# A change to a kernel

A Trainium2 kernel in raw Bass. Each change is traced through the code before it is run; then its result is given, and at the end why.

## The inputs

From the reference program:

~~~python
D_MODEL = 1024
BATCH = 1
SEQ = 256
DEPTH = 2
N_A_LAYERS = (DEPTH + 1) // 2
N_B_LAYERS = DEPTH // 2
DIFF_HEAD_DIM = 64
DIFF_V_DIM = 2 * DIFF_HEAD_DIM
DIFF_HEADS = D_MODEL // DIFF_V_DIM
MOBA_HEAD_DIM = 64
MOBA_HEADS = D_MODEL // MOBA_HEAD_DIM
MOBA_BLOCK = 256
MOBA_TOPK = 3
D_FF = 4 * D_MODEL
REL_BUCKETS = 32
REL_MAX_DIST = 128
REL_HEADS = 2 * DIFF_HEADS
Q_BLOCK = 128
DEEPNORM_ALPHA = (2 * DEPTH) ** 0.25
DEEPNORM_BETA = (8 * DEPTH) ** -0.25
LN_EPS = 1e-5
DEPTH_2 = 1
RET_HEADS = 4
RET_DK = 256
RET_DV = 256
RET_CHUNK = 128
MLA_HEADS = 8
MLA_NOPE = 128
MLA_ROPE = 64
MLA_V = 128
MLA_Q_LORA = 384
MLA_KV_LORA = 256
ATTN_BLOCK = 128
ROPE_THETA = 10000.0
N_GROUPS = 4
EXPERTS_PER_GROUP = 8
TOP_K = 2
D_EXPERT = 256
EPS = 1e-6
RET_QK_W = RET_HEADS * RET_DK
RET_V_W = RET_HEADS * RET_DV
MLA_V_W = MLA_HEADS * MLA_V
SPLITS = [RET_QK_W, RET_QK_W, RET_V_W, RET_V_W, MLA_Q_LORA, MLA_KV_LORA, MLA_ROPE, D_MODEL, D_MODEL]
IN_W = sum(SPLITS)
def setup_inputs(seed=0):
    out = dict(first_inputs(seed))
    for name, value in second_inputs(seed + 1).items():
        if name != "x":
            out[name + "_2"] = value
    return out
def setup_inputs(seed=0):
    import zlib
    import numpy as np
    out = dict(_drawn_inputs(seed))
    spreads = {}
    factors = {'lam_a': 8.0,
     'subln_a': 7.066,
     'b_ada_2': 2.784,
     'norm1_2': 6.261,
     'norm2_2': 4.839,
     'q_norm_2': 8.0,
     'kv_norm_2': 8.0,
     'b_grp_2': 6.046,
     'b_exp_2': 5.93,
     'final_norm_2': 2.834}
    for name, (base, spread) in spreads.items():
        noise = np.random.default_rng([zlib.crc32(name.encode()), seed]).standard_normal(out[name].shape)
        drawn = base * np.exp(spread * noise) if base else spread * noise
        out[name] = __import__('jax').numpy.asarray(drawn.astype(out[name].dtype))
    for name, factor in factors.items():
        out[name] = (out[name] * factor).astype(out[name].dtype)
    return out
~~~

## The kernel

This version passes the check below. Parts that the changes do not touch are left out, as marked.

~~~python
import math
from contextlib import ExitStack
import numpy as np
import concourse.bass as bass
from concourse import mybir
D = 1024
KT = D // 128
SEQ = 256
QT = SEQ // 128
D_FF = 4096
PAIRS = D_FF // 256
RING = 4
HALF = 1024
HIGHS = 4
RUN = 32
GROUPS = 128 // RUN
COPIES = GROUPS + RUN - 1
LOWS = 4
# ... lines 19 to 26 left out
MLA_SCALE = (128 + 64) ** -0.5
# ... lines 28 to 47 left out
B_ATT = [0, 48]
# ... lines 49 to 55 left out
B_GM = 123
B_RO = 127
# ... lines 58 to 66 stand in the diff
    return b % RING
def split_index(b):
    return b if b < B_UQ else b - 3
def half_index(b, k):
    return 2 * split_index(b) + k
# ... lines 72 to 75 left out
def program(nc, A):
# ... lines 77 to 79 left out
    with ctx:
# ... lines 81 to 94 left out
        o_tm = sb("o_tm", [128, QT, D])
        big = sb("big", [128, 6144])
# ... lines 97 to 108 left out
        lam_rows = stage[:, 0, 512:768]
# ... lines 110 to 117 left out
        head_ms = sb("head_ms", [128, QT, 8])
# ... lines 119 to 122 left out
        def con(name, rows=128):
            if name in LATE_AT:
                a, b = LATE_AT[name]
                if name == "mask":
                    return late_mask
                return stage[:, :, :].rearrange("p a b -> p (a b)")[:, a:b]
            a, b = CONST_AT[name]
            return consts[0:rows, a:b]
# ... lines 131 to 137 stand in the diff
        x_f = scr[:, 1, 0:1024].rearrange("p (b c n) -> p b c n", b=2, c=4)
        qn_t = big[:, 0:2048].rearrange("p (h t) -> p h t", h=8)
        kn_t = big[:, 2048:4096].rearrange("p (h t) -> p h t", h=8)
        v_mla = big[:, 4096:6144].rearrange("p (q n) -> p q n", q=2)
        ukv = (v_tm[:, :, :].rearrange("p q n -> p (q n)"), big[:, 4096:6144])
        rg = big[:, 0:2048].rearrange("p (q n) -> p q n", q=2)
# ... lines 144 to 187 left out
        def halves_of_tiles():
            return [(slice(4 * half, 4 * half + 4), slice(q * 128, (q + 1) * 128)) for q in range(QT)
# ... lines 190 to 197 stand in the diff
        up_bank, turn_bank, y_bank = pp[:, 0, :], pp[:, 1, :], (tp[:, 0, :], tp[:, 1, :])
        gather_bank = (turn_bank, y_bank[0], y_bank[1], turn_bank)
        def sem(name):
            return ctx.enter_context(nc.semaphore(name))
        w_full = [sem(f"w_full{i}") for i in range(RING)]
        e_full = [sem(f"e_full{i}") for i in range(12)]
        ada_full = [sem(f"ada_full{i}") for i in range(2)]
# ... lines 205 to 212 stand in the diff
            mla_merged wo_done out_stored out_ready
            r_stat r_rstd r_out lg_ready lg_copied lg_max lg_exp lg_m2 lg_e2 mask_ready pos_ready trips_ready
            sel_ready gsel_ready xe_ready xe_done e_used silu_done hid_done turn_ready turned_done y0_ready y0_done y1_done y0_low y1_low gate_done
            sums_ready final_chain
            """.split()}
# ... lines 218 to 222 left out
        def raw_half(b, k):
            s = ring[:, slot_of(b), :]
            if B_C <= b < B_RQK:
                return s[:, 704 * k:704 * k + 704]
            if is_cols(b):
                return s.rearrange("p (k n) -> p k n", k=8)[:, :, 128 * k:128 * k + 128]
            return s[:, HALF * k:HALF * k + HALF]
# ... lines 230 to 237 left out
        def high_half(b, k):
            return w_hi[:, half_index(b, k) % HIGHS, :]
        def low_half(b, k):
            return w_lo[:, half_index(b, k) % LOWS, :]
        def shaped(dst, raw):
            if len(raw.shape) == 3:
                return dst.rearrange("p (k n) -> p k n", k=raw.shape[1])
            return dst[:, 0:raw.shape[1]]
        @block.sync
        def _(sp):
# ... lines 248 to 257 left out
            def cols(a, n):
# ... lines 259 to 312 left out
            parts = [(w, 2 * pair + e) for pair in range(2) for w in (w1, w3, w2) for e in range(2)]
# ... lines 314 to 341 left out
        def _(pool):
# ... lines 343 to 356 left out
            pool.dma_start(lam_rows, bass.AP(A["lam_a"].tensor, 0, [[0, 128], [1, 256]])).then_inc(S["lam_in"], 16)
            pool.wait_ge(S["bias_copied"], 1)
            pool.dma_start(A["bias_dram"], bias_rows.unsqueeze(1).to_broadcast([16, COPIES, 512]))\
                .then_inc(S["bias_dram"], 16)
            pool.dma_start(brow[0:1, 0:4], A["b_grp_2"]).then_inc(S["small_in"], 16)
            pool.dma_start(brow[0:1, 4:36], A["b_exp_2"]).then_inc(S["small_in"], 16)
            link(pool.memset(mod[:, :], 0.0))
# ... lines 364 to 374 stand in the diff
                    if i >= 2:
                        pool.wait_ge(S["ada_step"], i - 1)
                    pool.dma_start(stage[:, i % 2, :], A["w_ada_2"][0, k * 128:(k + 1) * 128, j * 1024:(j + 1) * 1024])\
                        .then_inc(ada_full[i % 2], 16)
            def rows(src_g, src_b, i):
                pool.dma_start(rows_g, bass.AP(src_g.tensor, i * 1024, [[0, 128], [1, 1024]]))\
# ... lines 381 to 386 stand in the diff
            fetch(0, 26)
            pool.wait_ge(S["h_done"], 2)
            rows(A["ln1_g"], A["ln1_b"], 1)
            pool.wait_ge(S["h_done"], 3)
# ... lines 391 to 397 left out
            pool.wait_ge(S["o_done"], 20)
# ... lines 399 to 409 left out
            pool.wait_ge(S["half_used"], half_index(B_WO + 3, 1) + 1)
            link(pool.tensor_copy(place_t, turned[:, 0:256]))
            pool.tensor_copy(y_lo[:, 0, :], turned).then_inc(S["y0_low"], 1)
            pool.tensor_copy(y_lo[:, 1, :], turned).then_inc(S["y1_low"], 1)
# ... lines 414 to 424 stand in the diff
            def tile_to_feature_major(src, q):
                for half in range(2):
                    transposes([(128 * j, src[:, q, (4 * half + j) * 128:(4 * half + j + 1) * 128])
                                for j in range(4)])
            def to_feature_major(src):
# ... lines 430 to 436 stand in the diff
                    transposed()
                else:
                    inputs[0] += 4
                    pe.wait_ge(S["x_split"], inputs[0])
            def columns_to_feature_major(src, g):
                transposes([(256 * k + 128 * q, src[:, q, 256 * g + 128 * k:256 * g + 128 * k + 128])
# ... lines 443 to 447 left out
            def half_ready(b, k):
                pe.wait_ge(S["lo_ready"], half_index(b, k) + 1)
# ... lines 450 to 453 left out
            def arrive(b):
                pe.wait_ge(w_full[slot_of(b)], 16 * (b // RING + 1))
            def tokens_out(b, freed=None, by_tile=False, before=lambda i, j: None, cuts=(0, 512, 1024)):
# ... lines 457 to 474 left out
                if by_tile:
# ... lines 476 to 481 left out
                    for j in range(4):
                        last = part(3, j, 1)
                        if j % 2 == 1:
                            last.then_inc(S["half_used"], 1)
            def features_out(b, bank, before=lambda j: None):
                for j in range(4):
# ... lines 488 to 496 left out
                    if k == 1:
                        last.then_inc(S["half_used"], 1)
            def scores(n, c):
                pe.wait_ge(S["q_done"], n // 2 + 1)
                pe.wait_ge(S["k_done"], n // 2 + 1)
                if c == 7:
                    pe.wait_ge(S["nmax_ready"], n)
                elif 2 <= c < 6:
                    pe.wait_ge(S["o_done"], n - 1)
                for m in range(2):
                    p = slice(64 * m, 64 * m + 64)
                    bank = head_bank(c, m)
                    pe.matmul(bank[:, 0:128], q_t[p, c, 0:128], k_t[p, c, 0:128], start=True, stop=True)
                    last = pe.matmul(bank[:, 128:384], q_t[p, c, 128:256], k_t[p, c, :], start=True, stop=True)
                last.then_inc(S["sc_ready"], 1)
            turned_at = {}
            def att_turn(layer, n, c):
# ... lines 514 to 522 stand in the diff
                    pe.wait_ge(S["o_done"], n)
                maps = (0,) if layer == 0 else (0, 1)
                pe.wait_ge(S["v_done"], layer + 1)
                for m in maps:
                    w = 128 if layer == 0 else 64
                    cols = slice(128 * c + w * m, 128 * c + w * m + w)
                    for q in range(QT):
                        out = head_bank(c, q)[:, 384 + w * m:384 + w * m + w]
                        for kb in range(q + 1):
                            j = 0 if q == 0 else 1 + kb
                            last = pe.matmul(out, prob_t[:, c % 2, m, 128 * j:128 * j + 128], v_tm[:, kb, cols],
                                             start=(kb == 0), stop=(kb == q))
                last.then_inc(S["o_ready"], 1)
            def attention(layer):
                b = B_ATT[layer]
                def vectors(i, j):
                    if layer == 0 and (i, j) == (3, 0):
                        pe.wait_ge(S["vec_in"], 16 * len(VEC))
                        pe.transpose(pp[:, 1, 0:128], vec_rows[:, :], ident).then_inc(S["vec_mm"], 1)
                tokens_out(b, before=vectors)
                pe.wait_ge(S["bias_copied"], 1)
                def queries(i, before=lambda j: None):
                    if layer + i:
                        pe.wait_ge(S["q_done"], 4 * layer + i)
                    features_out(b + 4 + 2 * i, pp[:, 0, :], before=before)
                def keys(i, before=lambda j: None):
                    if layer + i:
                        pe.wait_ge(S["k_done"], 4 * layer + i)
# ... lines 551 to 573 left out
                def heads(g, count):
                    if layer == 0:
                        pe.wait_ge(S["o_scaled"], count)
                    pe.wait_ge(S["o_done"], n + 2 * g + 2)
                    columns_to_feature_major(o_tm, g)
                def out_block(i, tiles, before=lambda j: None):
                    for j in range(4):
                        k, half = divmod(j, 2)
                        before(j)
                        if half == 0:
                            half_ready(b + 12 + i, k)
                        for q in tiles:
                            last = product(acc[:, 2 * q + half, :], x_parts(2 * i + k, slice(q * 128, (q + 1) * 128)),
                                           w_parts(b + 12 + i, k, slice(512 * half, 512 * half + 512)),
                                           start=(i == 0 and k == 0), stop=(i == 3 and k == 1))
                        if half == 1 and 1 in tiles:
                            last.then_inc(S["half_used"], 1)
                    return last
                heads(0, 1)
# ... lines 593 to 615 stand in the diff
            def norm_transposes(i):
                for q in range(QT):
                    pe.wait_ge(S["ln_out"], QT * i + q + 1)
                    for half in range(2):
                        transposes([(128 * j, o_tm[:, q, (4 * half + j) * 128:(4 * half + j + 1) * 128])
                                    for j in range(4)])
                input_split()
            def mlp(layer):
                b = B_MLP[layer]
                def up(v):
                    j = PAIRS * layer + v
                    if v >= 2:
                        pe.wait_ge(S["relu_done"], j - 1)
# ... lines 629 to 635 left out
                def down(v):
                    pe.wait_ge(S["hid_ready"], PAIRS * layer + v + 1)
                    for j in range(4):
# ... lines 639 to 642 left out
                        if j % 2 == 1:
                            last.then_inc(S["half_used"], 1)
# ... lines 645 to 805 left out
            for h in range(4):
                pe.wait_ge(S["st_ready"], h + 1)
                cols = slice(256 * h, 256 * h + 256)
# ... lines 809 to 940 left out
        def _(act):
            groups = [0]
            def copied(dsts, scales=None, shifts=None):
                g = groups[0]
                groups[0] += 1
                act.wait_ge(S["tp_ready"], g + 1)
                off = 0
                for i, dst in enumerate(dsts):
                    n = dst.shape[1] if len(dst.shape) == 2 else dst.shape[1] * dst.shape[2]
                    src = tp[:, g % 2, off:off + n]
                    if len(dst.shape) == 3:
                        src = src.rearrange("p (a b) -> p a b", a=dst.shape[1])
# ... lines 953 to 959 left out
                last.then_inc(S["tp_done"], 1)
            def to_feature_major(dst, scale=None, shift=None, fast=True):
                for q in range(QT):
                    for half in range(2):
                        fs = range(4 * half, 4 * half + 4)
                        if scale is None:
                            copied([dst[:, 4 * half:4 * half + 4, q * 128:(q + 1) * 128]])
                        else:
                            copied([dst[:, f, q * 128:(q + 1) * 128] for f in fs], [scale(f) for f in fs],
# ... lines 969 to 976 stand in the diff
                    plain[0] += 1
                    act.wait_ge(S["tp_ready"], g + 1)
                    dst = x_hi[(slice(None),) + place]
                    src = tp[:, g % 2, :].rearrange("p (a b) -> p a b", a=dst.shape[1])
                    if scale is None:
                        last = act.activation(dst, src, ACT.Copy)
                    else:
                        last = act.activation(dst, src, ACT.Identity, scale=scale)
                    last.then_inc(S["xh_ready"], 1)
            def to_input(scale, shift, halves=(0, 1)):
                for half in halves:
                    n = inputs[0]
                    inputs[0] += 1
                    assert groups[0] == SHIFTED_AT[n // 4] + n % 4
                    if n >= 2:
# ... lines 992 to 1015 stand in the diff
                    for q in range(QT):
                        cols = slice(0, 128) if q == 0 else slice(128, 384)
                        last = act.activation(prob[:, b, m, cols], prob[:, b, m, cols], ACT.Exp,
                                              bias=nmax[:, b, 2 * q + m:2 * q + m + 1],
                                              accum_out=esum[:, b, 2 * q + m:2 * q + m + 1])
                last.then_inc(S["exp_done"], 1)
            def attention(layer):
                b = B_ATT[layer]
                high(b + 2, n=2)
                if layer == 0:
                    act.wait_ge(S["vec_mm"], 1)
                    act.activation(vec[:, :], pp[:, 1, 0:128], ACT.Copy).then_inc(S["vec_done"], 1)
# ... lines 1028 to 1030 left out
                act.activation(v_tm[:, 1, :], acc[:, 2:4, :].rearrange("p a b -> p (a b)"), ACT.Copy)\
                    .then_inc(S["v_done"], 1)
# ... lines 1033 to 1039 left out
                def queries(i):
                    used(b + 4 + 2 * i)
                    act.activation(q_t[:, 2 * i:2 * i + 2, :].rearrange("p a b -> p (a b)"), pp[:, 0, :], ACT.Copy)\
                        .then_inc(S["q_done"], 1)
                def weights_turned(c):
                    for m in range(1 if layer == 0 else 2):
                        copied([prob_t[:, c % 2, m, :]])
# ... lines 1047 to 1058 stand in the diff
                def heads_root(first, last, count):
                    if layer == 0:
                        act.wait_ge(S["osq_ready"], count)
                        act.activation(head_rstd[:, :, first:last], head_ms[:, :, first:last], ACT.Sqrt)\
                            .then_inc(S["osq_rstd"], 1)
                scale = lam_s[:, 1:2] if layer == 0 else None
# ... lines 1065 to 1075 stand in the diff
                    exps(n + 2 * i - 1, 1)
# ... lines 1077 to 1098 stand in the diff
                act.wait_ge(S["ln_stat"], QT * i + q + 1)
                act.activation(rstd[:, q:q + 1], sr[:, q:q + 1], ACT.Sqrt).then_inc(S["ln_rstd"], 1)
# ... lines 1101 to 1110 left out
            def mlp(layer):
                b = B_MLP[layer]
                for v in range(PAIRS):
                    j = PAIRS * layer + v
                    used(b + max(2 * v - 1, 0))
                    if j >= 2:
                        act.wait_ge(S["hid_ready"], j - 1)
                    act.activation(relu[:, v % 2, :], pp[:, v % 2, :], ACT.Relu).then_inc(S["relu_done"], 1)
# ... lines 1119 to 1235 left out
            for q in range(QT):
                last = act.activation(route[:, q, 40:44], route[:, q, 0:4], ACT.Exp, bias=route[:, q, 36:37],
                                      accum_out=route[:, q, 37:38])
# ... lines 1239 to 1251 left out
            with act.Fori(0, steps) as i:
                for pair in range(2):
# ... lines 1254 to 1260 left out
                    act.activation(turned, turn_bank, ACT.Copy).then_inc(S["turned_done"], 1)
# ... lines 1262 to 1279 left out
        def _(dve):
# ... lines 1281 to 1288 left out
            def used(b):
                dve.wait_ge(S["half_used"], half_index(b, 1) + 1)
# ... lines 1291 to 1298 stand in the diff
                    hi, lo = x_hi[(slice(None),) + place], x_lo[(slice(None),) + place]
                    src = tp[:, g % 2, :].rearrange("p (a b) -> p a b", a=hi.shape[1])
                    if scale is None:
# ... lines 1302 to 1328 stand in the diff
                    if i == 0:
                        dve.wait_ge(S["c_silu"], 1)
                        dve.wait_ge(S["badd_in"], 16)
                    dve.wait_ge(ada_full[i % 2], 16 * (i // 2 + 1))
                    if i >= 6:
                        dve.wait_ge(S["ada_step"], i - 5)
# ... lines 1335 to 1342 stand in the diff
                lam_init = 0.8 - 0.6 * math.exp(-0.3 * 0)
# ... lines 1344 to 1356 stand in the diff
                dve.tensor_scalar(nmax[:, b, :], nmax[:, b, :], -1.0, None, ALU.mult).then_inc(S["nmax_ready"], 1)
            def attention(layer):
                bl = B_ATT[layer]
                def keys(i):
                    used(bl + 5 + 2 * i)
# ... lines 1362 to 1369 stand in the diff
                    if layer == 1:
                        dve.reciprocal(rsum[:, b, :], esum[:, b, :]).then_inc(S["attw_ready"], 1)
# ... lines 1372 to 1377 left out
                    for q in range(QT):
                        cols = slice(0, 128) if q == 0 else slice(128, 384)
# ... lines 1380 to 1382 left out
                    for q in range(QT):
                        cols = slice(0, 128) if q == 0 else slice(128, 384)
# ... lines 1385 to 1387 left out
                    last.then_inc(S["attw_ready"], 1)
                def out(c):
                    if layer == 0:
                        return
                    b = c % 2
                    dve.wait_ge(S["o_ready"], 8 + c + 1)
                    for q in range(QT):
                        for m in range(2):
                            at = 128 * c + 64 * m
                            last = dve.tensor_scalar(o_tm[:, q, at:at + 64],
                                                     head_bank(c, q)[:, 384 + 64 * m:448 + 64 * m],
                                                     rsum[:, b, 2 * q + m:2 * q + m + 1], None, ALU.mult)
                    last.then_inc(S["o_done"], 1)
                low(bl + 2, n=3)
                if layer == 0:
# ... lines 1403 to 1405 left out
                    dve.tensor_reduce(lam_s[:, 0:2], lam_t[:, :, :], AX.X, ALU.add).then_inc(S["lam_ready"], 1)
                else:
                    gain_rows(2)
                low(bl + 5)
                if layer == 0:
                    mixing()
                low(bl + 6)
                keys(0)
# ... lines 1414 to 1420 stand in the diff
                def heads_scale(first, last, count):
                    if layer == 0:
                        dve.wait_ge(S["osq_rstd"], count)
                        for q in range(QT):
                            o3 = o_tm[:, q, 128 * first:128 * last].rearrange("p (h d) -> p h d", d=128)
                            r = head_rstd[:, q, first:last].unsqueeze(2).to_broadcast([128, last - first, 128])
                            ins = dve.tensor_tensor(o3, o3, r, ALU.mult)
                        ins.then_inc(S["o_scaled"], 1)
# ... lines 1429 to 1440 stand in the diff
                    if i == 3:
                        heads_scale(0, 4, 1)
                    keys(i)
                    if i < 3:
# ... lines 1445 to 1468 stand in the diff
                dve.wait_ge(S["rowsg_in"], 16 * count)
                dve.wait_ge(S["rowsb_in"], 16 * count)
                for q in range(QT):
                    link(dve.tensor_tensor(h_tm[:, q, :], o_tm[:, q, :], rows_g, ALU.mult))
                    last = dve.tensor_tensor(h_tm[:, q, :], h_tm[:, q, :], rows_b, ALU.add)
                    if q == 0:
                        link(last)
                last.then_inc(S["h_done"], 1)
                dve.wait_ge(S["h_done"], count)
# ... lines 1478 to 1489 left out
            def layer_norm(i, b):
                if i:
                    dve.wait_ge(S["h_done"], i)
# ... lines 1493 to 1495 left out
                def normalise(q):
                    dve.wait_ge(S["ln_rstd"], QT * i + q + 1)
# ... lines 1498 to 1582 left out
            def rotate(out1, out2, bank, cos, sin, done, count, tmp):
# ... lines 1584 to 1589 left out
                dve.tensor_tensor(out2, a[:, 1, :], b[:, 0, :], ALU.add).then_inc(done, 1)
                dve.wait_ge(done, count)
# ... lines 1592 to 1611 left out
            def rotate_rqk(i):
# ... lines 1613 to 1615 left out
                rotate(dst[:, 2 * h, :], dst[:, 2 * h + 1, :], pp[:, i % 2, :], con("cos_ret"), con("sin_ret"),
                       S["rk_done" if i % 2 else "rq_done"], h + 1, tmp if i < 2 else tmp_v)
# ... lines 1618 to 1624 stand in the diff
                dve.wait_ge(S["uq_ready"], 4 + a + 1)
                dve.wait_ge(S["uq_done"], 4 + a)
                rotate(pe_rope[:, 2 * a, :], pe_rope[:, 2 * a + 1, :], pp[:, a, :], con("cos_mla"), con("sin_mla"),
                       S["uq_done"], 5 + a, tmp)
            def second(c):
                dve.wait_ge(S["exp_done"], 16 + c + 1)
                dve.reciprocal(rsum[:, c % 2, :], esum[:, c % 2, :]).then_inc(S["attw_ready"], 1)
            def out(c):
                dve.wait_ge(S["o_ready"], 16 + c + 1)
                for q in range(QT):
                    for m in range(2):
                        at = 256 * c + 128 * m
                        last = dve.tensor_scalar(o_mla[:, q, at:at + 128],
                                                 acc[:, 2 * (c % 2) + q, 128 * m:128 * m + 128],
# ... lines 1639 to 1645 stand in the diff
            first(0)
            first(1)
            low(rqk_block(4))
            second(0)
            second(1)
# ... lines 1651 to 1685 left out
            for q in range(QT):
                for h in range(4):
                    j = 4 * q + h
                    cols = slice(256 * h, 256 * h + 256)
# ... lines 1690 to 1701 left out
            for half in range(2):
                for q in range(QT):
                    cols = slice(512 * half, 512 * half + 512)
# ... lines 1705 to 1820 left out
            for r in range(ROUNDS):
                part = plan[:, r * STEPS:(r + 1) * STEPS, :].rearrange("p s (w q e) -> p s w q e", w=2, q=2)
                for q in range(QT):
                    src = posn[:, q, :].rearrange("p (s e) -> p s e", e=4)
# ... lines 1825 to 1934 left out
~~~

## The check

Each version is built for the chip and then run in the instruction-level simulator with its race detector on. The run must end, and the outputs must be finite and agree with the reference within bounds. A version can fail by a data race, a semaphore race, a deadlock, NaN or inf, wrong values, a read of memory that it has not written, or a refusal by the build. The simulator fills memory that was never written with NaN and refuses most reads of bytes that still belong to an earlier tile. The race detector takes semaphore waits and drains, with what follows from them, as order. Queue order serves between TensorE's matmuls and transposes, except in the row-tile case below; on another engine it does not order a compute instruction's write after an earlier compute instruction's read, whatever the distance. It also counts as data races, when nothing orders them, two engines on one PSUM bank and 32-partition quadrant, reads included; two matmuls from different row tiles of one tiling mode into one bank and quadrant; and two Pool instructions in which different Q7 cores both read or both write the same 16 partitions, the cores being counted from each operand's start partition. A wait on an engine's compute instruction covers its earlier compute instructions. Most reads of SBUF or PSUM bytes last written under another tensor's name are refused, padding included.

## Change 1, to the kernel above

~~~diff
--- before.py
+++ after.py
@@ -58,9 +58,13 @@
 B_MO = 131
 B_WO = 135
 B_MOE = 139
-PLAIN = [0, 1, 2, 3, 9, 10, 13, 15, 34, 35, 40, 43] + list(range(64, 76))
+PLAIN = [0, 1, 2, 3, 9, 10, 14, 15, 34, 35, 42, 43] + list(range(64, 76))
 SHIFTED_AT = [16, 20, 44, 48]
 TP_LATENTS = 56
+def plain_done(g):
+    return sum(1 for p in PLAIN if p <= g)
+def turns_done(g):
+    return g + 1 - plain_done(g)
 def is_split(b):
     return b < B_UQ or B_UQ + 3 <= b < B_MOE
 def slot_of(b):
@@ -131,7 +135,7 @@
         ident = con("ident")
         vec_rows = scr[:, 1, 0:128]
         lam_t = scr[:, 1, 128:256].rearrange("p (a d) -> p a d", a=2)
-        bias = big[:, :].rearrange("p (h k) -> p h k", h=16)
+        bias = big[:, 0:4096].rearrange("p (h k) -> p h k", h=16)
         prob = scr[:, 0, :].rearrange("p (b m k) -> p b m k", b=2, m=2)
         prob_t = scr[:, 1, :].rearrange("p (b m k) -> p b m k", b=2, m=2)
         relu = scr[:, 0, 0:1024].rearrange("p (b n) -> p b n", b=2)
@@ -190,8 +194,10 @@
                     for half in range(2)]
         def quarter(g):
             return slice(2 * g, 2 * g + 2), slice(0, SEQ)
+        def head_banks(c):
+            return pp[:, :, :] if c >= 6 else acc[:, 2 * (c % 2):2 * (c % 2) + 2, :]
         def head_bank(c, m):
-            return pp[:, m, :] if c >= 6 else acc[:, 2 * (c % 2) + m, :]
+            return head_banks(c)[:, m, :]
         acc = ctx.enter_context(nc.psum_tensor("acc", [128, 4, 512], f32))
         pp = ctx.enter_context(nc.psum_tensor("pp", [128, 2, 512], f32))
         tp = ctx.enter_context(nc.psum_tensor("tp", [128, 2, 512], f32))
@@ -205,8 +211,8 @@
         S = {n: sem(n) for n in """
             w_used half_used hi_ready lo_ready xf_ready x_split xh_ready tile_ready sq_done u_split late_in mask_in consts_in x_in relb_in vec_in lam_in onehot_in rowsg_in rowsb_in small_in badd_in
             relb_set vecrow_set bias_mm bias_copied bias_dram bias_in vec_mm vec_done
-            tp_ready tp_done x_ready v_done q_done k_done sc_ready nmax_ready exp_done attw_ready o_ready o_done
-            osq_ready osq_rstd o_scaled ln_stat ln_rstd ln_out h_done up_ready relu_done hid_ready hid_used
+            tp_ready tp_done tp_split x_ready v_done q_done k_done sc_ready nmax_ready exp_done attw_ready o_ready o_done
+            oms_done osq_ready osq_rstd o_scaled ln_stat ln_rstd ln_out h_done up_ready relu_done hid_ready hid_used
             dve_chain act_chain pool_chain lam_ready lam_exp lam_done c_silu ada_step ada_done mod_mm mod_done modc_done acc_taken
             lat_copied lat_stat lat_rstd lat_done rq_done rk_done uqr_in ukv_in ukv_used kpe_done uq_ready uq_done pe_done vmla_done
             rv_done sret_ready st_ready y_ready y_done hn_stat hn_rstd rg_done gr_done yret_ready ret_merged gm_done
@@ -364,11 +370,9 @@
             pool.dma_start(mod[0:1, :], A["b_ada_2"]).then_inc(S["badd_in"], 16)
             pool.wait_ge(S["bias_dram"], 16)
             t = A["bias_dram"].tensor
-            for cols, at in ((slice(128, 384), 127), (slice(0, 128), 255)):
-                for a in range(GROUPS):
-                    src = bass.AP(t, at + (512 - RUN) * a,
-                                  [[512 - 1, RUN], [COPIES * 512, 16], [1, cols.stop - cols.start]])
-                    pool.dma_start(bias[RUN * a:RUN * a + RUN, :, cols], src).then_inc(S["bias_in"], 16)
+            for a in range(GROUPS):
+                src = bass.AP(t, 127 + (512 - RUN) * a, [[512 - 1, RUN], [COPIES * 512, 16], [1, 256]])
+                pool.dma_start(bias[RUN * a:RUN * a + RUN, :, :], src).then_inc(S["bias_in"], 16)
             def fetch(start, end):
                 for i in range(start, end):
                     k, j = divmod(i, 6)
@@ -381,6 +385,7 @@
                     .then_inc(S["rowsg_in"], 16)
                 pool.dma_start(rows_b, bass.AP(src_b.tensor, i * 1024, [[0, 128], [1, 1024]]))\
                     .then_inc(S["rowsb_in"], 16)
+            pool.wait_ge(S["q_done"], 3)
             rows(A["ln1_g"], A["ln1_b"], 0)
             pool.wait_ge(S["h_done"], 1)
             rows(A["ln2_g"], A["ln2_b"], 0)
@@ -414,11 +419,16 @@
         @block.tensor
         def _(pe):
             groups = [0]
+            def emptied(g):
+                if g in PLAIN:
+                    pe.wait_ge(S["tp_split"], plain_done(g))
+                else:
+                    pe.wait_ge(S["tp_done"], turns_done(g))
             def transposes(items):
                 g = groups[0]
                 groups[0] += 1
                 if g >= 2:
-                    pe.wait_ge(S["tp_done"], g - 1)
+                    emptied(g - 2)
                 for off, src in items:
                     last = pe.transpose(tp[:, g % 2, off:off + 128], src, ident)
                 last.then_inc(S["tp_ready"], 1)
@@ -430,7 +440,8 @@
                 for q in range(QT):
                     tile_to_feature_major(src, q)
             def transposed():
-                pe.wait_ge(S["tp_done"], groups[0])
+                emptied(groups[0] - 2)
+                emptied(groups[0] - 1)
             inputs = [0]
             def input_split():
                 if groups[0] - 1 in PLAIN:
@@ -514,9 +525,9 @@
                 pe.wait_ge(S["attw_ready"], n + 1)
                 for m in range(layer + 1):
                     transposes([(128 * j, prob[:, c % 2, m, 128 * j:128 * j + 128]) for j in range(3)])
-                turned_at[n] = groups[0]
+                turned_at[n] = groups[0] - 1
             def att_out(layer, n, c):
-                pe.wait_ge(S["tp_done"], turned_at[n])
+                emptied(turned_at[n])
                 if c == 6:
                     pe.wait_ge(S["nmax_ready"], n + 2)
                 elif c == 7:
@@ -593,23 +604,24 @@
                 heads(1, 1)
                 split = groups[0]
                 att_out(layer, n + 4, 4)
+                att_turn(layer, n + 5, 5)
                 scores(n + 6, 6)
-                pe.wait_ge(S["tp_done"], split)
+                emptied(split - 2)
+                emptied(split - 1)
                 pe.wait_ge(S["o_done"], n + 5)
                 out_block(0, [0])
-                att_turn(layer, n + 5, 5)
+                scores(n + 7, 7)
+                att_out(layer, n + 5, 5)
                 out_block(1, [0])
-                att_out(layer, n + 5, 5)
+                att_turn(layer, n + 6, 6)
                 pe.wait_ge(S["o_done"], n + 6)
-                out_block(0, [1], lambda j: scores(n + 7, 7) if j == 2 else None)
-                out_block(1, [1])
-                att_turn(layer, n + 6, 6)
-                heads(2, 2)
+                out_block(0, [1])
+                att_out(layer, n + 6, 6)
+                att_turn(layer, n + 7, 7)
+                out_block(1, [1], lambda j: heads(2, 2) if j == 2 else None)
+                att_out(layer, n + 7, 7)
                 input_split()
-                out_block(2, [0, 1], lambda j: att_out(layer, n + 6, 6) if j == 2 else None)
-                att_turn(layer, n + 7, 7)
-                att_out(layer, n + 7, 7)
-                heads(3, 3)
+                out_block(2, [0, 1], lambda j: heads(3, 3) if j == 3 else None)
                 input_split()
                 out_block(3, [0]).then_inc(S["tile_ready"], 1)
                 out_block(3, [1])
@@ -969,8 +981,9 @@
                                    None if shift is None else [shift(f) for f in fs])
             inputs = [0]
             plain = [0]
-            def to_input_plain(scale=None, parts=None):
-                for place in (halves_of_tiles() if parts is None else map(quarter, parts)):
+            def to_input_plain(scale=None, parts=None, count=4):
+                at = plain[0] % 4
+                for place in (halves_of_tiles()[at:at + count] if parts is None else map(quarter, parts)):
                     g = groups[0]
                     groups[0] += 1
                     assert g == PLAIN[plain[0]]
@@ -992,24 +1005,30 @@
                         act.wait_ge(S["x_split"], n - 1)
                     fs = range(4 * half, 4 * half + 4)
                     copied([x_f[:, n % 2, f % 4, :] for f in fs], [scale(f) for f in fs], [shift(f) for f in fs])
+            def high_part(b, k):
+                if k == 0:
+                    act.wait_ge(w_full[slot_of(b)], 16 * (b // RING + 1))
+                x = half_index(b, k)
+                if x >= HIGHS:
+                    act.wait_ge(S["half_used"], x - HIGHS + 1)
+                raw = raw_half(b, k)
+                act.activation(shaped(high_half(b, k), raw), raw, ACT.Copy).then_inc(S["hi_ready"], 1)
             def high(b, n=1):
                 for bb in range(b, b + n):
-                    act.wait_ge(w_full[slot_of(bb)], 16 * (bb // RING + 1))
                     for k in range(2):
-                        x = half_index(bb, k)
-                        if x >= HIGHS:
-                            act.wait_ge(S["half_used"], x - HIGHS + 1)
-                        raw = raw_half(bb, k)
-                        act.activation(shaped(high_half(bb, k), raw), raw, ACT.Copy).then_inc(S["hi_ready"], 1)
+                        high_part(bb, k)
             def column(name, i=0):
                 at = VEC[name][0] + i
                 return vec[:, at:at + 1]
             def used(b):
                 act.wait_ge(S["half_used"], half_index(b, 1) + 1)
-            to_input_plain()
+            to_input_plain(count=2)
+            high_part(B_ATT[0], 0)
+            to_input_plain(count=2)
+            high_part(B_ATT[0], 1)
             act.wait_ge(S["bias_mm"], 1)
             act.activation(bias_rows, pp[0:16, 0, :], ACT.Copy).then_inc(S["bias_copied"], 1)
-            high(B_ATT[0], n=2)
+            high(B_ATT[0] + 1)
             def exps(n, b):
                 act.wait_ge(S["nmax_ready"], n + 1)
                 for m in range(2):
@@ -1047,12 +1066,16 @@
                 def out(c):
                     if layer == 0:
                         act.wait_ge(S["o_ready"], c + 1)
-                        banks = pp if c >= 6 else acc[:, 2 * (c % 2):2 * (c % 2) + 2, :]
+                        act.activation(o_tm[:, :, 128 * c:128 * c + 128], head_banks(c)[:, :, 384:512], ACT.Copy)\
+                            .then_inc(S["o_done"], 1)
+                def squares(c):
+                    if layer == 0:
+                        act.wait_ge(S["o_done"], c + 1)
                         for q in range(QT):
-                            act.activation(lam_rows[:, 128 * q:128 * q + 128], banks[:, q, 384:512], ACT.Square,
-                                           accum_out=head_ms[:, q, c:c + 1])
-                        act.activation(o_tm[:, :, 128 * c:128 * c + 128], banks[:, :, 384:512], ACT.Copy)\
-                            .then_inc(S["o_done"], 1)
+                            last = act.activation(lam_rows[:, 128 * q:128 * q + 128],
+                                                  o_tm[:, q, 128 * c:128 * c + 128], ACT.Square,
+                                                  accum_out=head_ms[:, q, c:c + 1])
+                        last.then_inc(S["oms_done"], 1)
                 n = 8 * layer
                 queries(0)
                 high(b + 6, n=2)
@@ -1065,11 +1088,13 @@
                 for i in range(1, 4):
                     if i >= 2:
                         weights_turned(2 * i - 3)
+                    exps(n + 2 * i - 2, 0)
                     queries(i)
                     if i >= 2:
                         out(2 * i - 3)
-                    exps(n + 2 * i - 2, 0)
                     high(b + 6 + 2 * i)
+                    if i >= 2:
+                        squares(2 * i - 3)
                     if i == 3:
                         heads_root(0, 4, 1)
                     weights_turned(2 * i - 2)
@@ -1077,22 +1102,27 @@
                     if i < 3:
                         out(2 * i - 2)
                         high(b + 7 + 2 * i)
+                        squares(2 * i - 2)
                 to_input_plain(scale, range(2))
                 out(4)
                 high(b + 13)
+                squares(4)
                 weights_turned(5)
+                exps(n + 6, 0)
                 out(5)
-                exps(n + 6, 0)
+                squares(5)
+                weights_turned(6)
+                exps(n + 7, 1)
                 heads_root(4, 6, 2)
+                out(6)
+                squares(6)
+                weights_turned(7)
                 high(b + 14)
-                weights_turned(6)
                 to_input_plain(scale, [2])
-                exps(n + 7, 1)
-                out(6)
+                out(7)
+                squares(7)
+                heads_root(6, 8, 3)
                 high(b + 15)
-                weights_turned(7)
-                out(7)
-                heads_root(6, 8, 3)
                 to_input_plain(scale, [3])
                 high(B_MLP[layer])
             def norm_root(i, q):
@@ -1291,8 +1321,9 @@
             inputs = [0]
             input_groups = [g + i for g in SHIFTED_AT for i in range(4)]
             plain = [0]
-            def split_plain(scale=None, parts=None):
-                for place in (halves_of_tiles() if parts is None else map(quarter, parts)):
+            def split_plain(scale=None, parts=None, count=4):
+                at = plain[0] % 4
+                for place in (halves_of_tiles()[at:at + count] if parts is None else map(quarter, parts)):
                     g = PLAIN[plain[0]]
                     plain[0] += 1
                     dve.wait_ge(S["xh_ready"], plain[0])
@@ -1302,27 +1333,29 @@
                         last = dve.tensor_tensor(lo, src, hi, ALU.subtract)
                     else:
                         last = dve.scalar_tensor_tensor(lo, src, scale, hi, ALU.mult, ALU.subtract)
-                    last.then_inc(S["tp_done"], 1)
+                    last.then_inc(S["tp_split"], 1)
             def split_input():
                 for q in range(QT):
                     for half in range(2):
                         n, g = inputs[0], input_groups[inputs[0]]
                         inputs[0] += 1
-                        dve.wait_ge(S["tp_done"], g + 1)
+                        dve.wait_ge(S["tp_done"], turns_done(g))
                         at = slice(4 * half, 4 * half + 4), slice(q * 128, (q + 1) * 128)
                         link(dve.tensor_copy(x_hi[:, at[0], at[1]], x_f[:, n % 2, :, :]))
                         dve.tensor_tensor(x_lo[:, at[0], at[1]], x_f[:, n % 2, :, :], x_hi[:, at[0], at[1]],
                                           ALU.subtract).then_inc(S["x_split"], 1)
+            def low_part(b, k):
+                x = half_index(b, k)
+                dve.wait_ge(S["hi_ready"], x + 1)
+                if x >= LOWS:
+                    dve.wait_ge(S["half_used"], x - LOWS + 1)
+                raw = raw_half(b, k)
+                dve.tensor_tensor(shaped(low_half(b, k), raw), raw, shaped(high_half(b, k), raw),
+                                  ALU.subtract).then_inc(S["lo_ready"], 1)
             def low(b, n=1):
                 for bb in range(b, b + n):
                     for k in range(2):
-                        x = half_index(bb, k)
-                        dve.wait_ge(S["hi_ready"], x + 1)
-                        if x >= LOWS:
-                            dve.wait_ge(S["half_used"], x - LOWS + 1)
-                        raw = raw_half(bb, k)
-                        dve.tensor_tensor(shaped(low_half(bb, k), raw), raw, shaped(high_half(bb, k), raw),
-                                          ALU.subtract).then_inc(S["lo_ready"], 1)
+                        low_part(bb, k)
             def ada(start, end):
                 for i in range(start, end):
                     k, j = divmod(i, 6)
@@ -1335,8 +1368,11 @@
                     part = mod[:, j * 1024:(j + 1) * 1024]
                     dve.scalar_tensor_tensor(part, stage[:, i % 2, :], act_c[:, k:k + 1], part, ALU.mult, ALU.add)\
                         .then_inc(S["ada_done" if i == 47 else "ada_step"], 1)
-            split_plain()
-            low(B_ATT[0], n=2)
+            split_plain(count=2)
+            low_part(B_ATT[0], 0)
+            split_plain(count=2)
+            low_part(B_ATT[0], 1)
+            low(B_ATT[0] + 1)
             def mixing():
                 dve.wait_ge(S["lam_exp"], 1)
                 link(dve.tensor_tensor(lam_s[:, 0:1], lam_s[:, 3:4], lam_s[:, 2:3], ALU.subtract))
@@ -1344,13 +1380,12 @@
                 link(dve.tensor_scalar(lam_s[:, 0:1], lam_s[:, 0:1], -lam_init, None, ALU.add))
                 dve.wait_ge(S["vec_done"], 1)
                 link(dve.tensor_scalar(lam_s[:, 1:2], column("subln_a"), 1.0 - lam_init, None, ALU.mult))
-            def soft_first(k, b, bias_of, scale, bank_of):
+            def soft_first(k, b, pieces, scale):
                 dve.wait_ge(S["sc_ready"], k + 1)
                 if k >= 2:
                     dve.wait_ge(S["o_ready"], k - 1)
-                for m in range(2):
-                    last = dve.scalar_tensor_tensor(prob[:, b, m, :], bank_of(m)[:, 0:384], scale, bias_of(m),
-                                                    ALU.mult, ALU.add)
+                for cols, banks, added in pieces:
+                    last = dve.scalar_tensor_tensor(prob[:, b, :, cols], banks, scale, added, ALU.mult, ALU.add)
                 link(last)
                 dve.tensor_reduce(nmax[:, b, 0:2], prob[:, b, :, 0:128], AX.X, ALU.max)
                 link(dve.tensor_reduce(nmax[:, b, 2:4], prob[:, b, :, 128:384], AX.X, ALU.max))
@@ -1362,8 +1397,10 @@
                     dve.tensor_copy(k_t[:, 2 * i:2 * i + 2, :].rearrange("p a b -> p (a b)"), pp[:, 1, :])\
                         .then_inc(S["k_done"], 1)
                 def first(c):
-                    soft_first(8 * layer + c, c % 2, lambda m: bias[:, 2 * c + m, :], 0.125,
-                               lambda m: head_bank(c, m))
+                    banks, b2 = head_banks(c), bias[:, 2 * c:2 * c + 2, :]
+                    soft_first(8 * layer + c, c % 2,
+                               ((slice(0, 128), banks[:, :, 0:128], b2[:, :, 128:256]),
+                                (slice(128, 384), banks[:, :, 128:384], b2)), 0.125)
                 def second(c):
                     b = c % 2
                     dve.wait_ge(S["exp_done"], 8 * layer + c + 1)
@@ -1414,7 +1451,7 @@
                 low(bl + 7)
                 def heads_stat(first, last):
                     if layer == 0:
-                        dve.wait_ge(S["o_done"], last)
+                        dve.wait_ge(S["oms_done"], last)
                         ms = head_ms[:, :, first:last]
                         link(dve.tensor_scalar(ms, ms, 1.0 / 128, LN_EPS, ALU.mult, ALU.add))
                         dve.reciprocal(ms, ms).then_inc(S["osq_ready"], 1)
@@ -1429,12 +1466,12 @@
                 scale = lam_s[:, 1:2] if layer == 0 else None
                 for i in range(1, 4):
                     if layer == 0 and i == 1:
-                        dve.wait_ge(S["bias_in"], 16 * 2 * GROUPS)
+                        dve.wait_ge(S["bias_in"], 16 * GROUPS)
                     first(2 * i - 2)
                     if i >= 2:
                         out(2 * i - 3)
+                    second(2 * i - 2)
                     low(bl + 6 + 2 * i)
-                    second(2 * i - 2)
                     if i == 3:
                         heads_stat(0, 4)
                     first(2 * i - 1)
@@ -1445,24 +1482,24 @@
                         out(2 * i - 2)
                         second(2 * i - 1)
                         low(bl + 7 + 2 * i)
+                second(5)
                 split_plain(scale, range(2))
                 out(4)
-                second(5)
+                first(6)
                 low(bl + 13)
-                first(6)
                 out(5)
+                second(6)
+                first(7)
                 heads_stat(4, 6)
-                second(6)
+                second(7)
+                out(6)
                 heads_scale(4, 6, 2)
                 low(bl + 14)
                 split_plain(scale, [2])
-                first(7)
-                out(6)
-                low(bl + 15)
-                second(7)
                 out(7)
                 heads_stat(6, 8)
                 heads_scale(6, 8, 3)
+                low(bl + 15)
                 split_plain(scale, [3])
                 low(B_MLP[layer])
             def gain_rows(count):
@@ -1618,7 +1655,7 @@
             rotate_rqk(0)
             low(rqk_block(2))
             rotate_rqk(1)
-            dve.wait_ge(S["tp_done"], TP_LATENTS)
+            dve.wait_ge(S["tp_done"], turns_done(TP_LATENTS - 1))
             rotate(pe_rope[:, 4, :], pe_rope[:, 5, :], pe_rope[:, 4:6, :].rearrange("p a b -> p (a b)"),
                    con("cos_mla"), con("sin_mla"), S["kpe_done"], 1, tmp)
             for a in range(2):
@@ -1639,7 +1676,9 @@
                                                  rsum[:, c % 2, 2 * q + m:2 * q + m + 1], None, ALU.mult)
                 last.then_inc(S["o_done"], 1)
             def first(c):
-                soft_first(16 + c, c % 2, lambda m: con("mask"), MLA_SCALE, lambda m: acc[:, 2 * (c % 2) + m, :])
+                banks = acc[:, 2 * (c % 2):2 * (c % 2) + 2, 0:384]
+                soft_first(16 + c, c % 2, ((slice(0, 384), banks,
+                                            con("mask").unsqueeze(1).to_broadcast([128, 2, 384])),), MLA_SCALE)
             low(rqk_block(3))
             rotate_rqk(2)
             dve.wait_ge(S["mask_in"], 16)
~~~

### Trace

1. The diff, in order.
- `PLAIN`: 13 becomes 14 and 40 becomes 42. `plain_done` and `turns_done` are added.
- `bias` shrinks to `big[:, 0:4096]`, 16 heads by 256 columns. `head_banks` is added.
- New semaphores are `tp_split` and `oms_done`.
- Pool issues four bias DMAs instead of eight, and waits `q_done` 3 before the first `rows`.
- PE gets `emptied(g)`, a changed `transposed` and `turned_at`, and a reordered tail of `attention`.
- ACT gets `count` in `to_input_plain`, `high_part`, `out` split into `out` and `squares`, and a reordered tail.
- DVE gets `count`, `low_part`, `tp_split` increments, `turns_done` waits, a two-bank `soft_first`, `heads_stat` on `oms_done`, and a reordered tail. The `bias_in` and `TP_LATENTS` waits change.
- MLA `first` uses a broadcast mask.

2. Do the group numbers match the new PE order? Layer 0: input 0-3, turns 0-4 are 4-8, heads 9 and 10, turns 5, 6, 7 are 11, 12, 13, and heads 14 and 15. Layer 1 starts after shifted groups 16-23. Turns 0-4 take two groups each, 24-33. Heads are 34 and 35, turns 5, 6, 7 are 36-41, and heads are 42 and 43. Both fit `PLAIN`, and ACT handles the same order: turned 5, 6, 7, then parts [2] and [3]. `SHIFTED_AT` 44 still follows.

3. Do the split counters free the right bank? `copied` on ACT increments `tp_done`; only `split_plain` on DVE increments `tp_split`, after waiting `xh_ready`, which covers ACT's read. Each semaphore has one engine as incrementer. Group 11: `emptied(9)` waits `tp_split` 5. Group 14: `emptied(12)` waits `tp_done` 13-7+... corrected in the next step.

4. `turns_done(12)` is 13 minus the six plain groups 0-3, 9, 10, so 7. The turns done by then are 4-8, 11, 12, which is 7. `turned_at` for layer 1 turn 7 is 41: 42-10=32. `turns_done(55)` is 56-12=44, all ACT copies. `transposed()` names the last two groups; earlier ones were waited for at issue. Other `tp_done` users in left-out lines cannot be checked.

5. Are the bias values kept? Formerly columns 128:384 came from offset 127 and columns 0:128 from 255. Now 256 columns come from 127; `b2[:, :, 128:256]` begins at 127+128=255, and 128:384 uses all of `b2`. Partition blocks are `RUN`=32 by `GROUPS`=4, so all 128 are written. `16 * GROUPS` is 64, four DMAs. The largest index within a head is 127+1440+15841+255=17663, below 35*512=17920.

6. Are the new `soft_first` operands legal? `prob[:, b, :, cols]` is [128,2,128] or [128,2,256], the banks slice has the same shape, and the addend is SBUF. One PSUM tensor input stays within the Trainium skill's PSUM page, which allows VectorE at most one. The two pieces cover 0:384 exactly. The mask broadcast is [128,2,384] against `acc[..., 0:384]`. Both banks are read at once, and PE touches neither before `nmax_ready` or `attw_ready`.

7. Start of ACT and DVE: `plain[0] % 4` gives 0 then 2, slices 0:2 and 2:4. Later part-less calls would start at 12, a multiple of 4. `high_part(0,0)` waits `w_full[0]`; k=1 follows on the same queue. `low_part` waits `hi_ready` 1 then 2, in ACT's order. No cycle on printed lines.

8. Can `squares` race? `out(c)` copies to `o_tm` and increments `o_done`; `squares(c)` waits `o_done` c+1, so the same-engine read is ordered. All c from 0 to 7 appear. `heads_scale` overwrites `o_tm` on DVE only after `heads_stat` waited `oms_done` 4, 6, 8. `lam_rows` scratch lies in `stage`; `fetch` writes it only after `h_done`, which follows `oms_done` 8.

9. PSUM reuse. `scores(7)` waits `nmax_ready` 7, so `first(6)` has read `pp`. `att_out(6)` waits `nmax_ready` 8, so `first(7)` has read it. `att_out(7)` waits `o_done` 7, so `out(6)` is finished. `out_block(0,[0])` writes acc 0,1 after `o_done` 5, and `out_block(0,[1])` writes acc 2,3 after `o_done` 6. Transposes inside an accumulation use `tp`, other banks.

10. Same-engine write after read on DVE, layer 1. `second(6)` writes `rsum[0]`, read by `out(4)`. It waits on `exps(6)`, which waited on `first(6)`'s `nmax_ready`, issued after `out(4)`. `second(7)` is covered through `first(7)`, which follows `out(5)`. `second(5)` moved ahead of `out(4)`; its buffer was read by `out(3)`, before `first(5)`. `second(4)` goes through `first(4)`, after `out(2)`.
`esum` and `prob`: `first(7)` follows `second(5)` and waits `o_ready` 6. `prob_t[0]` for turn 6 is written after a `tp_ready` issued past `att_out(4)`; turn 7 is issued past `att_out(5)`. All ordered.

11. Deadlock in the tail? ACT's `exps(4)` needs `scores(4)`, which needs `q_done` 3 and not the moved `queries(3)`. DVE's `second(5)` needs `exps(5)`, before ACT's plain groups. PE `att_turn(5)` needs `attw_ready` 6 and `tp_split` 5 (layer 1: both 34 and 35), which wait for nothing later on PE. `first(6)` needs `scores(6)`. `exps(6)` and `second(6)` follow. `scores(7)` follows once lo of block 12 is there.
ACT `weights_turned(6)` needs `out_block(1,[0])`, hence lo of 13: halves 26, 27 need `half_used` 23, 24, from block 11. `first(7)` precedes `exps(7)`. `heads_root` 2 meets `heads_stat(4, 6)`, and DVE's `second(7)` follows from `exps(7)`.
`high(14)`, halves 28, 29, needs 25, 26, given by `out_block(0,[1])`. `heads(2,2)` at j=2 needs `o_scaled` 2, before DVE's `low(14)`. `high(15)` needs 27, 28, from `out_block(1,[1])`. `heads(3,3)` at j=3 needs `o_scaled` 3, before `low(15)`. The next block's half 33 needs 30, after j=3. The chain drains.

12. Loop turns before that: DVE `second(2i-2)` precedes `low(b+6+2i)`, and ACT `exps` precedes `queries(i)`. For i=2, `scores(2)` needs `q_done` 2 and `o_done` 1, both earlier. The PE loop lines are left out, but none of these values comes from a moved later item. Pool's `q_done` 3 wait delays only `rows`; `h_done` comes later.

13. Is the output data complete? Out blocks 0 to 3 read parts 0-1, 2-3, 4-5, 6-7, gated by groups 9, 10, 14, 15 (34, 35, 42, 43). Start is at i=0, k=0 per bank.

14. Every suspicion closes on printed lines. The riskiest new access is `squares` reading `o_tm` against the in-place `heads_scale`, closed by `dve.wait_ge(S["oms_done"], last)`. What remains is an unseen `tp_done` or `bias_in` user. The forecast is a pass.

Verdict before the run: it passes the check (chance of passing: 84 in 100).

### Result

The version passed the check. It also gave the right result on a Trainium2 chip.

## Why change 1 passed

A near version failed with a semaphore race:

~~~text
SemaphoreRace: PE (I-1266) waits for semaphore $149 tp_done >= 11, which can be met by DVE (I-8369) (incremented it to 11) and also by Activation (I-6933) (incremented it to 12): on hardware the wait may pass after either.
~~~

From that version to this one (the hunks that bear on the fault; 4 others are left out):

~~~diff
--- before.py
+++ after.py
@@ -62,4 +62,8 @@
 SHIFTED_AT = [16, 20, 44, 48]
 TP_LATENTS = 56
+def plain_done(g):
+    return sum(1 for p in PLAIN if p <= g)
+def turns_done(g):
+    return g + 1 - plain_done(g)
 def is_split(b):
     return b < B_UQ or B_UQ + 3 <= b < B_MOE
@@ -208,5 +212,5 @@
             w_used half_used hi_ready lo_ready xf_ready x_split xh_ready tile_ready sq_done u_split late_in mask_in consts_in x_in relb_in vec_in lam_in onehot_in rowsg_in rowsb_in small_in badd_in
             relb_set vecrow_set bias_mm bias_copied bias_dram bias_in vec_mm vec_done
-            tp_ready tp_done x_ready v_done q_done k_done sc_ready nmax_ready exp_done attw_ready o_ready o_done
+            tp_ready tp_done tp_split x_ready v_done q_done k_done sc_ready nmax_ready exp_done attw_ready o_ready o_done
             oms_done osq_ready osq_rstd o_scaled ln_stat ln_rstd ln_out h_done up_ready relu_done hid_ready hid_used
             dve_chain act_chain pool_chain lam_ready lam_exp lam_done c_silu ada_step ada_done mod_mm mod_done modc_done acc_taken
@@ -416,9 +420,14 @@
         def _(pe):
             groups = [0]
+            def emptied(g):
+                if g in PLAIN:
+                    pe.wait_ge(S["tp_split"], plain_done(g))
+                else:
+                    pe.wait_ge(S["tp_done"], turns_done(g))
             def transposes(items):
                 g = groups[0]
                 groups[0] += 1
                 if g >= 2:
-                    pe.wait_ge(S["tp_done"], g - 1)
+                    emptied(g - 2)
                 for off, src in items:
                     last = pe.transpose(tp[:, g % 2, off:off + 128], src, ident)
@@ -597,5 +607,6 @@
                 att_turn(layer, n + 5, 5)
                 scores(n + 6, 6)
-                pe.wait_ge(S["tp_done"], split)
+                emptied(split - 2)
+                emptied(split - 1)
                 pe.wait_ge(S["o_done"], n + 5)
                 out_block(0, [0])
@@ -1323,5 +1334,5 @@
                     else:
                         last = dve.scalar_tensor_tensor(lo, src, scale, hi, ALU.mult, ALU.subtract)
-                    last.then_inc(S["tp_done"], 1)
+                    last.then_inc(S["tp_split"], 1)
             def split_input():
                 for q in range(QT):
~~~

The weak place is the moved `att_turn(layer, n + 5, 5)`. It now issues group 11 after a wait for the split of group 9 only, before PE waits for the split of group 10. ACT's `copied` finishes group 11 with a `tp_done` increment, and nothing makes that follow DVE's `split_plain` of group 10.

In the near version both engines incremented `tp_done`. The wait for 11 is likely `pe.wait_ge(S["tp_done"], split)` with `split` 11. The message says DVE's increment to 11 or Activation's to 12 can meet it. If ACT's lands first, PE may pass before the split of group 10. `out_block(0, [0])` reads only parts 0 and 1, from group 9; parts 2 and 3, from group 10, are first read by `out_block(1, [0])`. In the printed version that block also waits for the low half of block 13, which DVE makes after the split, so the message shows an ambiguous wait and not a wrong value.

Here `split_plain` ends in `last.then_inc(S["tp_split"], 1)` and `copied` alone drives `tp_done`. `emptied(split - 2)` and `emptied(split - 1)` wait for `tp_split` 5 and 6, which only DVE's in-order splits can give.

In the kernel before the change, the `split` wait stood before `att_turn(layer, n + 5, 5)`, so ACT had no group 11 to count yet. The deciding rule, that a wait must not be meetable by one engine's increment and also, instead of it, by another engine's unordered one, comes from the message.

The trace in hindsight. The forecast was right. Step 3 decided it: "Each semaphore has one engine as incrementer", with steps 2 and 4 fixing the group numbers. It did not say that the moved turn 5 made this necessary.

Step 3's "13-7+..." is false: six plain groups are at or below 12, so 13-6=7, as step 4 corrects. Step 12's "delays only `rows`" is false: `fetch(0, 26)` and the later Pool work queue behind the same wait, harmlessly, since `h_done` 1 gates them too.

Steps 4 and 12 rested partly on left-out lines. The result settles the doubt about an unseen `tp_done` or `bias_in` user for this check.

To carry over. When a reorder lets one engine's work overtake another's and both increment one semaphore, check every wait on it for a second increment that can reach the value; a separate counter for each engine, with recounted thresholds, closes this case.
